# A change to a kernel

A Trainium2 kernel in raw Bass. Each change is traced through the code before it is run; then its result is given, and at the end why.

## The inputs

From the reference program:

~~~python
D_MODEL = 1024
BATCH = 1
SEQ = 1024
DEPTH = 1
DEC_BATCH = 8
DEC_SEQ = 4
PAST_LEN = 8192
PAGE_SIZE = 128
H_A = 4
HD_A = 128
D_A = H_A * HD_A
CONV_W = 4
GDN_CHUNK = 64
H_B = 4
DH_B = 64
D_B = H_B * DH_B
SGU_CHUNK = 128
H_C = 4
N_C = 64
D_C = H_C * N_C
RANK_W = 64
RANK_A = 64
RANK_G = 128
D_MIX = D_A + D_B + D_C
AB_SPLITS = (D_A, D_A, D_A, D_A, H_A, H_A, D_B, D_B)
C_SPLITS = (D_C, D_C, D_C, RANK_W, RANK_A, RANK_G)
C_OFF = sum(AB_SPLITS)
N_C_IN = sum(C_SPLITS)
N_IN = C_OFF + N_C_IN
N_GROUPS = 4
EXPERTS_PER_GROUP = 4
N_EXPERTS = N_GROUPS * EXPERTS_PER_GROUP
TOP_K_IN_GROUP = 2
D_FF_E = 512
NORM_EPS = 1e-6
LN_EPS = 1e-5
GN_EPS = 64e-5
kernel_name = "hymba_style_gdn_sgu_rwkv7_hmoe_step"
~~~

The reference program's inputs, by name, type and shape:

~~~text
x_prompt: float32 [1, 1024, 1024]
x_sample: float32 [8, 4, 1024]
state_gdn: float32 [1, 8, 4, 128, 128]
state_gdn_conv: float32 [1, 8, 3, 1536]
state_rwkv: float32 [1, 8, 4, 64, 64]
state_rwkv_shift: float32 [1, 8, 1024]
norm_mix: float32 [1, 1024]
norm_ffn: float32 [1, 1024]
norm_final: float32 [1024]
w_in: float32 [1, 1024, 3592]
gdn_conv_w: float32 [1, 4, 1536]
gdn_a_log: float32 [1, 4]
gdn_dt_bias: float32 [1, 4]
gdn_norm_w: float32 [1, 128]
sgu_ln_w: float32 [1, 256]
sgu_ln_b: float32 [1, 256]
sgu_w: float32 [1, 4, 128, 128]
sgu_b: float32 [1, 4, 128]
rwkv_mu: float32 [1, 1024]
rwkv_w0: float32 [1, 256]
rwkv_w_up: float32 [1, 64, 256]
rwkv_a0: float32 [1, 256]
rwkv_a_up: float32 [1, 64, 256]
rwkv_g_up: float32 [1, 128, 256]
rwkv_k_k: float32 [1, 256]
rwkv_k_a: float32 [1, 256]
rwkv_r_k: float32 [1, 4, 64]
rwkv_ln_w: float32 [1, 256]
rwkv_ln_b: float32 [1, 256]
w_out: float32 [1, 1024, 1024]
router_group_w: float32 [1, 1024, 4]
router_group_b: float32 [1, 4]
router_expert_w: float32 [1, 1024, 16]
router_expert_b: float32 [1, 16]
expert_w_gate: float32 [1, 16, 1024, 512]
expert_w_up: float32 [1, 16, 1024, 512]
expert_w_down: float32 [1, 16, 512, 1024]
~~~

## The kernel

This version passes the check below. Parts that the changes do not touch are left out, as marked.

~~~python
from contextlib import ExitStack
import math
import numpy as np
import concourse.bass as bass
from concourse import mybir
ds = bass.ds
F32 = mybir.dt.float32
U32 = mybir.dt.uint32
I32 = mybir.dt.int32
ALU = mybir.AluOpType
ACT = mybir.ActivationFunctionType
AX_X = mybir.AxisListType.X
P = 128
D = 1024
KD = D // P
SEQ = 1024
NT = SEQ // P
NB, TB = 8, 4
NS = NB * TB
NTOK = SEQ + NS
NEXT = NTOK + NB
TILES = NT + 1
CH = 352
H = 4
HA = 128
HC = 64
CW = 4
DA, DB, DC = H * HA, H * HC, H * HC
# ... lines 29 to 36 left out
ROWS = {}
_at = 0
for _n, _r in (("norm_mix", 8), ("norm_ffn", 8), ("gdn_conv_w", 48), ("rwkv_mu", 8), ("rwkv_w0", 2), ("rwkv_a0", 2),
               ("rwkv_k_k", 2), ("rwkv_k_a", 2), ("rwkv_r_k", 2), ("rwkv_ln_w", 2), ("rwkv_ln_b", 2),
               ("gdn_norm_w", 1)):
# ... lines 42 to 48 stand in the diff
FIN_SEMS = "w x0 x1 x2 x3 x4 x5 x6 x7 x8 ones rstd y out".split()
GATE_PE = {"columns": 1, "transposes": 2, "sums": 3, "rows": 4}
GATE_ACT = {"columns": 1, "exps": 2, "decays": 3, "rows": 4}
# ... lines 52 to 57 stand in the diff
ROUND = 1.5 * 2.0 ** 23
NE, NG, EPG, FF = 16, 4, 4, 512
# ... lines 60 to 66 left out
    def sb(self, name, *shape, dt=F32):
        return self.stack.enter_context(self.nc.sbuf_tensor(name, list(shape), dt))
def bc(ap, axis, n):
    u = ap.unsqueeze(axis)
    shape = list(u.shape)
    shape[axis] = n
    return u.to_broadcast(shape)
# ... lines 74 to 86 left out
def make_masks(pool, m, s):
# ... lines 88 to 127 left out
    g.nop().then_inc(s.masks, 1)
def build(nc, A, O, debug=None):
    with ExitStack() as root:
        root.enter_context(nc.allow_non_contiguous_dma(reason="small transposed parameters and state rows"))
        def sems(prefix, names):
            return Names(**{n: root.enter_context(nc.semaphore(prefix + n)) for n in names})
        s = Names(**{n: nc.alloc_semaphore(name="s_" + n) for n in SEMS})
        ps = root.enter_context(nc.psum_tensor("ps", [P, 8, 512], F32))
        C = Ctx(nc, root)
        m = Names()
        m.ident, m.ones, m.causal, m.blk64 = (C.sb(n, P, P) for n in ("ident", "ones", "causal", "blk64"))
# ... lines 139 to 142 left out
        vecs = C.sb("vecs", P, NROWS)
        m.omka = C.sb("one_minus_ka", P, 2)
# ... lines 145 to 152 left out
        Q = Ctx(nc, persist)
# ... lines 154 to 159 left out
        def vec(name, i=0, n=1):
            a = ROWS[name][0] + i
            return vecs[:, a:a + n]
        pre = [Q.sb(f"pre_{u}", P, 3 + SEQ + NB * (3 + TB)) for u in range(2)]
        kk = [pre[c][:, 0:NTOK] for c in range(2)]
        def place(name, off, *shape):
            with ExitStack() as area:
                if off:
                    area.enter_context(nc.sbuf_tensor("below_" + name, [P, off], F32))
                return area.enter_context(nc.sbuf_tensor(name, list(shape), F32))
        LATE = 14592
        vbn = place("vbn", 0, P, 2, NTOK)
        m.sguS = place("sgu_wT_sample", 2112, NS, H, NS)
# ... lines 173 to 176 left out
        hT = place("hT", 4032, P, KD, NEXT)
# ... lines 178 to 199 left out
        near_inv = {x: nc.dram_tensor(f"near_inverse_rows_{x}", [P, 32, 32], F32, kind="Internal").ap() for x in "AC"}
        gc_rows = nc.dram_tensor("log_decay_rows", [NT * H, P], F32, kind="Internal").ap()
        gc_sample = nc.dram_tensor("sample_log_decay_rows", [H, NS], F32, kind="Internal").ap()
        order = ["v0", "v1", "u0", "u1"] + [f"q{j}" for j in range(12)] + ["c2", "c3", "tails", "c6", "c7", "c0"] \
# ... lines 204 to 206 left out
        at = {b: n for n, b in enumerate(order)}
        weighted = [b for b in order if b[0] in "vuqcz"]
        base = {"v": COL_U + DB, "u": COL_U, "q": 0, "c": COL_C, "z": 3 * DA}
        rows = lambda i: P if i < NT else NS
# ... lines 211 to 213 left out
        rowtab = stage[0:NROWS, 0:P]
        cs_in = stage[0:NB * 3, 640:640 + 3 * DA]
        hp_in = stage[0:NB, 2176:2176 + D]
        x = [stage[:, 3200 + i * D:3200 + (i + 1) * D] for i in range(NT)] + [zg[:, 1, 0:D]]
        junk = zg[:, 0, 0:D]
        dg = [bb[:, 0, u * P:u * P + P] for u in range(2)]
        sguw = lw[:, 0, 0:H * P].rearrange("p (h n) -> p h n", h=H)
        last_rows = lw[0:1 + NB, 1, 0:D]
# ... lines 222 to 232 left out
        tails_rows = vbf[0:3 + NB * 3, 0:3 * DA]
# ... lines 234 to 240 stand in the diff
            u = at[b] % 2
# ... lines 242 to 250 stand in the diff
                def load_x(i):
                    src = A["x_prompt"][0, i * P:i * P + P, :] if i < NT else A["x_sample"].rearrange("b t d -> (b t) d")
                    sp.dma_start(x[i][0:rows(i), :], src).then_inc(x_in[i], 16)
# ... lines 254 to 259 left out
                load_w(0)
# ... lines 261 to 267 stand in the diff
                        (sgb[0:64, :, :], A["sgu_b"][0].rearrange("(c x) t -> x c t", x=2)[0].partition_broadcast(64)),
# ... lines 269 to 272 left out
                    sp.dma_start(dst, src).then_inc(s.small, 16)
                sp.wait_ge(s.wgz, 1)
                sp.dma_start(wg[:, :, 0:2 * H], A["w_in"][0, :, COL_GATE:COL_U].rearrange("(k p) c -> p k c", p=P)).then_inc(s.small, 16)
                def decays_in():
                    sp.wait_ge(s.gate_act, GATE_ACT["rows"])
                    sp.dma_start(gc_rows, gcr[:]).then_inc(s.gco, 16)
                    sp.dma_start(gc_sample, gcs[:]).then_inc(s.gco, 16)
                    sp.wait_ge(s.gco, 32)
                    for r in BLOCKS:
                        sp.dma_start(decA[r], gc_rows[:, r].partition_broadcast(32)).then_inc(s.decay_in, 16)
                def to_instances(x, n, rows, inv):
                    sp.wait_ge(s.near_rows, n)
                    sp.dma_start(near[x], rows[:]).then_inc(s.near_out, 16)
# ... lines 286 to 288 left out
                def norms_by_head(n):
                    sp.wait_ge(s.rs, n + 1)
                    sp.dma_start(norm_rows[n], acc[n][0:P:32, :]).then_inc(s.rs_out, 16)
                    sp.wait_ge(s.rs_out, 16 * (n + 1))
                    sp.wait_ge(s.rs_in, 16 * H * n)
                    for i in range(H):
                        sp.dma_start(spread[n][i], norm_rows[n, i].partition_broadcast(P)).then_inc(s.rs_in, 16)
                for j in range(2, len(weighted)):
                    b = weighted[j]
                    sp.wait_ge(s.pj, at[weighted[j - 2]] + 1)
# ... lines 299 to 307 left out
                    if b == "z0":
                        sp.wait_ge(s.invA, 1)
                        sp.dma_start(near_inv["A"], invA[:]).then_inc(s.near_out, 16)
# ... lines 311 to 313 left out
                    if b == "z2":
                        sp.wait_ge(s.invC, 1)
                        sp.dma_start(near_inv["C"], invC[:]).then_inc(s.near_out, 16)
# ... lines 317 to 319 left out
            def _(pool):
                make_ident(pool, m, s)
                pool.memset(wg[:], 0.0).then_inc(s.wgz, 1)
                make_masks(pool, m, s)
                for b in range(NB):
                    for h in range(H):
                        pool.dma_start(m.sguS[TB * b:TB * b + TB, h, TB * b:TB * b + TB],
                                       A["sgu_w"][0, h, 0:TB, 0:TB].rearrange("t s -> s t")).then_inc(s.samp_w, 16)
                pool.wait_ge(s.samp_w, 16 * NB * H)
                pool.tensor_tensor(m.sguS[:], m.sguS[:], bc(m.causal4[:], 1, H), ALU.mult).then_inc(s.sguS, 1)
                pool.wait_ge(s.shc, 2)
                pool.dma_start(O["shift_prompt"].rearrange("o b d -> (o b) d"), last_rows[0:1, :]).then_inc(s.shift_out, 16)
                pool.dma_start(O["shift_sample"].rearrange("o b d -> (o b) d"), last_rows[1:1 + NB, :]).then_inc(s.shift_out, 16)
# ... lines 333 to 345 left out
                pool.wait_ge(s.ev, at["tails"] + 1)
                pool.dma_start(O["gdn_conv_prompt"][0, 0], tails_rows[0:3, :]).then_inc(s.out_c, 16)
                pool.dma_start(O["gdn_conv_sample"].rearrange("o b j c -> (o b j) c"), tails_rows[3:27, :]).then_inc(s.out_c, 16)
                pool.wait_ge(s.shift_out, 32)
# ... lines 350 to 357 left out
            def _(pe):
                def scaled_tile(i):
                    n, b = rows(i), 4 + 2 * (i % 2)
                    pe.wait_ge(s.dg, i + 1)
                    if i >= 2:
                        pe.wait_ge(s.hT, i - 1)
                    for k in range(KD):
                        last = pe.matmul(ps[:, b + k // 4, (k % 4) * P:(k % 4) * P + n], x[i][0:n, k * P:k * P + P], dg[i % 2][0:n, 0:n],
                                         start=True, stop=True)
                    last.then_inc(s.xT, 1)
                def begin(b):
                    j = weighted.index(b)
                    pe.wait_ge(w_in[j % 2], 16 * (j // 2 + 1))
                    if at[b] >= 2:
                        pe.wait_ge(s.ev, at[b] - 1)
# ... lines 373 to 396 left out
                def last_tokens(half):
                    for k in range(4):
                        last = pe.transpose(ps[0:1 + NB, 7, k * P:k * P + P], hT[:, 4 * half + k, SEQ - 1:NTOK:TB], m.ident[:])
                    last.then_inc(s.shT, 1)
# ... lines 401 to 407 left out
                def mix(i):
                    t0, k, n = batches[i]
                    pe.wait_ge(s.vn, i + 1)
                    if i == 2:
                        pe.wait_ge(s.sguS, 1)
                    if i >= 1:
                        pe.wait_ge(s.vout, i)
                    w = sguT if n == P else m.sguS
                    for j in range(k):
                        for h in range(H):
                            last = pe.matmul(ps[64 * (h % 2):64 * (h % 2) + 64, 6 + j // 2, (j % 2) * 256 + (h // 2) * P:(j % 2) * 256 + (h // 2) * P + n],
# ... lines 419 to 427 stand in the diff
                chunk("v0", 0)
                for i in range(4, 7):
                    scaled_tile(i)
                pe.wait_ge(s.hT, 6)
                chunk("v0", 1)
# ... lines 433 to 439 stand in the diff
                    last = pe.transpose(ps[:, 3, 288 + NB * k:288 + NB * k + NB], hp_in[:, k * P:k * P + P], m.ident[0:NB, 0:NB])
                last.then_inc(s.setupT, 1)
                pe.wait_ge(s.hT, TILES)
# ... lines 443 to 449 stand in the diff
                last_tokens(0)
                columns("u0")
                pe.wait_ge(s.sgTd, 1)
                pe.wait_ge(s.shc, 1)
                pe.wait_ge(s.ev, at["v1"] + 1)
# ... lines 455 to 460 left out
                values(2)
# ... lines 462 to 468 stand in the diff
                            pe.matmul(ps[NS * c:NS * c + NS, 6, 0:256], wg[:, k, :], hT[:, k, 256 * c:256 * c + 256], start=(k == 0), stop=(k == KD - 1))
                    for k in range(KD):
                        last = pe.matmul(ps[0:NS, 6, 256:256 + NS], wg[:, k, :], hT[:, k, SEQ:NTOK], start=(k == 0), stop=(k == KD - 1))
# ... lines 472 to 488 left out
                for j in range(1, 12):
                    columns(f"q{j}", lambda c: log_decay_sums() if (j, c) == (10, 0) else log_decay_rows() if (j, c) == (11, 0) else None)
                    if j == 3:
                        pe.wait_ge(s.vc, 3)
                        pe.wait_ge(s.shc, 2)
# ... lines 494 to 504 left out
                def part(n, *cs):
                    def parts():
                        if n == 0 and cs[0] == 0:
                            pe.wait_ge(s.gate_act, GATE_ACT["rows"])
# ... lines 509 to 541 left out
                pe.wait_ge(s.ev, at["tails"] - 1)
# ... lines 543 to 550 left out
                for j, (wt, lo, hi, blk, c0) in enumerate((
                        (lora, 0, 64, 6, 0), (lora, 0, 64, 6, 1), (lora, 64, 128, 6, 0), (lora, 64, 128, 6, 1),
                        (gup, 0, 128, 7, 0), (gup, 0, 128, 7, 1))):
                    pe.wait_ge(s.ev, at[f"l{j}"] - 1)
# ... lines 555 to 561 left out
                def columns_z3(c):
                    if c == 0:
                        begin("z3")
                        pe.wait_ge(s.ev, at["z2"] + 1)
                    if c == 2:
                        pe.wait_ge(s.zte, 1)
                    for k in range(KD):
                        last = pe.matmul(ps[:, (4, 5, 4)[c], 0:CH], wbuf[weighted.index("z3") % 2][:, k, :], hT[:, k, c * CH:c * CH + CH],
                                         start=(k == 0), stop=(k == KD - 1))
                    last.then_inc(s.zt, 1)
# ... lines 572 to 588 stand in the diff
                    act.wait_ge(x_in[i], 16)
                    act.activation(junk[0:n, :], x[i][0:n, :], ACT.Square, accum_out=ssq[0:n, i, 0:1])
                    act.drain()
                    act.activation(ssq[0:n, i, 1:2], ssq[0:n, i, 0:1], ACT.Ln, scale=1.0 / D, bias=NORM_EPS)
                    act.drain()
                    act.activation(ssq[0:n, i, 0:1], ssq[0:n, i, 1:2], ACT.Exp, scale=-0.5).then_inc(s.rstd, 1)
                def out(b, dst, f, bias=0.0):
                    act.wait_ge(s.pj, at[b] + 1)
                    act.activation(dst.rearrange("p (a n) -> p a n", n=CH), pbank(b)[:, :, 0:CH], f, bias=bias).then_inc(s.ev, 1)
                def out_conv(j):
                    b, u = f"q{j}", j % 2
                    act.wait_ge(s.pj, at[b] + 1)
                    if j == 0:
                        act.wait_ge(s.vec, 1)
                    if j >= 2:
                        act.wait_ge(s.conv, j - 1)
                    act.activation(pre[u][:, 3:3 + 2 * CH].rearrange("p (a n) -> p a n", n=CH), pbank(b)[:, 0:2, 0:CH], ACT.Copy)
# ... lines 606 to 609 left out
                def out_shift(j):
                    b, n = f"c{j}", shift_order.index(j)
                    buf, bufS = shift[n % 2], shiftS[n % 2][:]
                    act.wait_ge(s.pj, at[b] + 1)
# ... lines 614 to 620 left out
                def squares(n):
                    act.wait_ge(s.shift_out, 32)
# ... lines 623 to 627 left out
                def square(c):
                    act.wait_ge(s.kr, c + 1)
                    act.wait_ge(s.rs_out, 32)
# ... lines 631 to 655 left out
                for j in range(12):
# ... lines 657 to 684 left out
                    if j == 10:
                        act.wait_ge(s.gate_pe, GATE_PE["rows"])
# ... lines 687 to 700 left out
                act.wait_ge(s.pj, at["tails"] + 1)
# ... lines 702 to 718 left out
                act.wait_ge(s.pj, at["l5"] + 1)
# ... lines 720 to 733 left out
                prompt.act_first(act)
# ... lines 735 to 740 left out
                prompt.act_tiles(act, out_z3)
                prompt.act_last(act)
            @block.vector
            def _(dve):
                for u in range(2):
                    dve.memset(pre[u][:, 0:3], 0.0)
# ... lines 747 to 756 stand in the diff
                    if i >= 2:
                        dve.wait_ge(s.xT, i - 1)
                    dve.tensor_scalar(dg[i % 2][0:n, 0:n], m.ident[0:n, 0:n], ssq[0:n, i, 0:1], None, ALU.mult).then_inc(s.dg, 1)
                def channels(i):
                    n, b = rows(i), 4 + 2 * (i % 2)
                    dve.wait_ge(s.xT, i + 1)
                    dve.tensor_tensor(hT[:, :, tokens(i):tokens(i) + n], ps[:, b:b + 2, :].rearrange("p a (k n) -> p (a k) n", n=P)[:, :, 0:n],
# ... lines 764 to 769 stand in the diff
                    channels(i)
# ... lines 771 to 776 stand in the diff
                dve.wait_ge(s.sgT, 1)
                dve.tensor_tensor(sguT[:], ps[:, 6, :].rearrange("p (h t) -> p h t", h=H), bc(m.causal[:], 1, H), ALU.mult).then_inc(s.sgTd, 1)
                def last_tokens(half):
                    dve.wait_ge(s.shT, half + 1)
                    dve.tensor_copy(last_rows[:, half * 512:half * 512 + 512], ps[0:1 + NB, 7, :]).then_inc(s.shc, 1)
# ... lines 782 to 787 left out
                def centre(i):
                    t0, k, n = batches[i]
                    src = ps[0:n, 6:8, :].rearrange("p a (h d) -> p (a h) d", d=HC)[:, 0:k * H, :]
# ... lines 791 to 796 left out
                    dve.tensor_tensor(c3, src, bc(mu, 2, HC), ALU.subtract).then_inc(s.vc, 1)
# ... lines 798 to 811 left out
                def gate(i):
# ... lines 813 to 815 left out
                    for c in range(2):
                        o = tmp.rearrange("p t h d -> p (t h d)")[:, c * 512:c * 512 + k * n]
                        src = ps[:, 6:8, :].rearrange("p a (j c n) -> p (a j) c n", j=2, c=2)[:, 0:k, c, 0:n]
# ... lines 819 to 827 left out
                def conv(j):
                    u = j % 2
                    dve.wait_ge(s.ev, at[f"q{j}"] + 1)
# ... lines 831 to 846 left out
                def shifted(j):
                    buf, bufS = shift[shift_order.index(j) % 2], shiftS[shift_order.index(j) % 2][:]
                    dve.wait_ge(s.ev, at[f"c{j}"] + 1)
# ... lines 850 to 916 left out
                def early_decays(e):
# ... lines 918 to 920 left out
                    if e == 2:
                        dve.wait_ge(s.pj, at["tails"] + 1)
# ... lines 923 to 942 left out
                conv(0)
# ... lines 944 to 950 stand in the diff
                scale(2)
# ... lines 952 to 979 left out
                dve.wait_ge(s.ev, at["l3"] + 1)
                for c in range(2):
                    dve.scalar_tensor_tensor(kc_part, bb[:, c, :], vec("rwkv_k_a", c), cb[:, 2 + c, :], ALU.mult, ALU.mult)
                    dve.drain()
                    dve.scalar_tensor_tensor(cb[:, 2 + c, :], cb[:, 2 + c, :], m.omka[:, c:c + 1], kc_part, ALU.mult, ALU.add).then_inc(s.kc, 1)
# ... lines 985 to 1011 left out
                dve.wait_ge(s.pj, at["l5"] + 1)
# ... lines 1013 to 1015 left out
                prompt.dve_first(dve)
                prompt.dve_tiles(dve)
# ... lines 1018 to 1024 stand in the diff
                      weight=F.sb("slot_weights", P, TABLE), first=F.sb("first_slot", P, NE + 4 + RING, dt=U32))
# ... lines 1026 to 1039 stand in the diff
        return place("p_" + name, at_end[0] - (math.prod(shape[1:]) + 7 & ~7), *shape)
    MR, LB = sb("MR", P, H, 2, P), sb("LB", P, H, P)
# ... lines 1042 to 1061 left out
    gq, at, KR = [gq0, gq1], [at0, at1], [KR0, KR1]
# ... lines 1063 to 1075 left out
    def pool_tiles(pool):
# ... lines 1077 to 1084 left out
        def keys(e):
            pool.wait_ge(s.e123, e + 1)
            if e == 0:
                pool.wait_ge(pr.bk, 1)
# ... lines 1089 to 1107 left out
        pool.wait_ge(pr.near_out, NEAR_OUT["inverse_A"])
        decays(0)
        pool.wait_ge(pr.mixd, 8)
# ... lines 1111 to 1113 left out
        pool.wait_ge(pr.pj, z3 - 1)
# ... lines 1115 to 1143 left out
                pool.tensor_tensor(rk[:], rk[:], bc(g.vec("rwkv_r_k", 0, 2), 2, P), ALU.mult).then_inc(s.bon, 1)
# ... lines 1145 to 1497 left out
    def dve_tiles(dve):
# ... lines 1499 to 1512 left out
        for t in range(-1, NT):
# ... lines 1514 to 1558 left out
            def gated():
                dve.wait_ge(s.sqo, now)
                dve.scalar_tensor_tensor(g.zg[:, :, cols(t)], bank(6), g.vec("gdn_norm_w"), g.zg[:, :, cols(t)], ALU.mult, ALU.mult).then_inc(s.og, 1)
# ... lines 1562 to 1604 left out
    def decay_rows(sp, e):
        sp.dma_start(gq[e % 2][:], gc_rows[e * H:e * H + H, :].partition_broadcast(P)).then_inc((s.gq0, s.gq1)[e % 2], 16)
    def sp_first(sp):
        sp.wait_ge(pr.near_gram, 1 + NT)
        decay_rows(sp, 0)
    def sp_tiles(sp):
        for e in range(NT):
            if e == 0:
                sp.wait_ge(s.nz, 1)
                sp.wait_ge(pr.near_out, NEAR_OUT["inverse_A"])
                sp.wait_ge(pr.near_out, NEAR_OUT["inverse_C"])
# ... lines 1616 to 1618 left out
            for x in "AC":
                for b, r in enumerate(BLOCKS):
                    sp.dma_start(TTs[x][e % 2][r, b % 2], near_inv[x][32 * b + 4 * e:32 * b + 4 * e + 4].rearrange("h c i -> c h i")).then_inc(
                        (s.near0, s.near1)[e % 2], 16)
            if e == 1:
                sp.wait_ge(pr.zt, 3)
# ... lines 1625 to 1628 left out
        S_in, z_in, _ = sample_views(g)
        sp.wait_ge(s.trv, NT)
# ... lines 1631 to 1636 stand in the diff
            for q in range(2):
                sp.dma_start(z_in[r, q, :, h // 2, r], A["state_rwkv"][0, 4 * q:4 * q + 4, h].rearrange("b v k -> v b k")).then_inc(early.z, 16)
        for h in range(H):
            sp.dma_start(S_in[h], A["state_gdn"][0, :, h].rearrange("b k v -> k b v")).then_inc(early.s, 16)
    def act_last(act):
        act.wait_ge(s.Sup, NT)
        act.dma_start(O["gdn_prompt"][0, 0].rearrange("h k v -> k h v"), S[:]).then_inc(early.final, 16)
        act.wait_ge(s.fin, 1)
        for x in range(2):
            r = slice(64 * x, 64 * x + 64)
            act.dma_start(O["rwkv_prompt"][0, 0].rearrange("(c x) v k -> x v c k", x=2)[x], Zp[r, :, r]).then_inc(early.final, 16)
    return Names(pool_tiles=pool_tiles, pe_tiles=pe_tiles, act_first=act_first, act_tiles=act_tiles, act_last=act_last, dve_first=dve_first,
                 dve_tiles=dve_tiles, sp_first=sp_first, sp_tiles=sp_tiles)
TAIL_SEMS = """zeros xo i4 gql mk mkc zt zc scan aex e123 krb krk eg kqd dtp dexp gA gAd kdc gC gCd tokc tt1 fl t1 yl ym wl tt2 X xq Xc xc vn pp vnew pc
o y on ysc yn oT bon yT sout tokm vm sc dS Sup dz zadd zdec zo zof st_out w x0 x1 wr wrn out x2 h2 h2p hT hTd h2o0 h2o1 lp lpc lg lgd rs chosen tot rank
exd ex row rw slot id table once""".split()
def sample_views(g):
    S = [g.qkv[:, 8 + h, 0:SEQ].rearrange("p (b v) -> p b v", b=NB) for h in range(H)]
    zin = g.lw[:, :, 0:SEQ].rearrange("p q (b c k) -> p q b c k", b=4, c=2)
    Z = g.cb[:, 4:6, 0:SEQ].rearrange("p q (b c k) -> p q b c k", b=4, c=2)
    return S, zin, Z
def mixed_rows(g):
    return [g.zg[:, k, :] for k in range(4)] + [g.ub[:, k, :] for k in range(2)] + [g.cb[:, 6 + k, :] for k in range(2)]
# ... lines 1660 to 1666 stand in the diff
    tokm = g.bb[:, 1, 0:SEQ].rearrange("p (x b v) -> p x b v", x=2, b=NB)
    h2T = [g.kk[u][:, 0:D].rearrange("p (k n) -> p k n", k=KD) for u in range(2)]
    h2 = [g.cb[:, u, 0:D] for u in range(2)]
    mix = mixed_rows(g)
    sm = slice(SEQ, NTOK)
    order = list(range(NT - 1)) + [NT, NT - 1]
    rows = lambda i: P if order[i] < NT else NS
    where = lambda i: sm if order[i] == NT else slice(order[i] * P, order[i] * P + P)
    LAST = TILES - 1
# ... lines 1676 to 1683 stand in the diff
        gmx, den = (T.sb(k, P, TILES) for k in ("r_gmax", "r_den"))
        top = T.sb("r_top_logits", P, 2, TILES)
        better = T.sb("r_better", P, TILES * (1 + NG), EPG)
        place = T.sb("r_place", P, 2, TILES, NG + NE)
        before_t = T.sb("r_chosen_before", P, TILES - 1, NE)
        valid = route.valid
# ... lines 1690 to 1698 left out
        quad, back = T.sb("column_group", P, 1), T.sb("rows_behind", P, 1)
        fours = T.sb("r_fours", P, 1)
# ... lines 1701 to 1707 stand in the diff
        l4 = T.sb("lev1_by_head", NS, H, NS)
        mk = T.sb("s_masks", P, 171)
# ... lines 1710 to 1713 left out
        gch, eg, egn = (wide(a).rearrange("p (h n) -> p h n", h=H) for a in range(5, 8))
        tok = g.cb[:, 2, 0:192].rearrange("p (x k) -> p x k", x=3)
# ... lines 1716 to 1722 stand in the diff
        el = T.sb("s_chunk_decay", P, 2, NB)
# ... lines 1724 to 1726 left out
        r = [slice(64 * (h % 2), 64 * (h % 2) + 64) for h in range(H)]
# ... lines 1728 to 1734 stand in the diff
        parts = ((0, NT - 1), (NT - 1, TILES))
        counts, totals, table, table4 = ps[:, 6, 0:TILES * NE], ps[:, 3, 0:NE], ps[:, 4, 0:TABLE], ps[:, 5, 0:TABLE]
        table_w = ps[:, 7, 128:128 + TABLE]
        once = place[0:2 * ROWS_SLOT].rearrange("p c t n -> p (c t n)")[:, 0:TABLE]
        i4 = route.i4
        by_group = lambda a: a.rearrange("p h n -> p (h n)")
        with nc.Block() as block:
            @block.sync
            def _(sp):
# ... lines 1744 to 1757 stand in the diff
                    sp.dma_start(sum_rows[where(i), :], x_tile(i)).then_inc(s.xo, 16)
                for i in range(6):
                    out_rows(i)
                    if i == 0:
# ... lines 1762 to 1768 stand in the diff
                out_rows(6)
                out_rows(7)
                sp.wait_ge(s.zof, 1)
                for h in range(H):
                    for a in range(2):
                        sp.dma_start(O["rwkv_sample"][0, 4 * a:4 * a + 4, h].rearrange("b v k -> v b k"), zin[r[h], a, :, h // 2, r[h]]).then_inc(s.st_out, 16)
# ... lines 1775 to 1777 left out
                load_gate_up(sp, A, wgu[0], 0, moe_sems.g0)
                sp.wait_ge(s.st_out, 16 * 3 * H)
                load_down(sp, A, wd[0], 0, moe_sems.d0)
                sp.wait_ge(s.h2o0, 16 * ((TILES + 1) // 2))
                sp.wait_ge(s.h2o1, 16 * (TILES // 2))
                sp.wait_ge(s.xo, 16 * (TILES + 2))
            @block.gpsimd
            def _(pool):
# ... lines 1786 to 1807 left out
                pool.tensor_tensor(windows(qbm[:]), by_seq(g.qkv[:, 0:4, sm]), by_seq(eg), ALU.mult).then_inc(s.kqd, 1)
# ... lines 1809 to 1819 left out
                for h in range(H):
                    zz = Z[r[h], :, :, h // 2, r[h]]
# ... lines 1822 to 1824 left out
                for c in range(2):
                    of_c = slice(c * TILES, c * TILES + TILES)
                    pool.tensor_tensor(Aid[:, of_c, 0:ROWS_SLOT], Arow[:, of_c], behind[:], ALU.mult).then_inc(s.id, 1)
            @block.tensor
            def _(pe):
                def project(i, half, ks=range(KD)):
                    n = rows(i)
                    if i >= 1 and ks[0] == 0:
                        pe.wait_ge(s.x2, 2 * (i - 1) + half + 1)
# ... lines 1834 to 1837 left out
                def transposes(i, halves=(0, 1)):
# ... lines 1839 to 1841 left out
                    elif i >= 1:
                        pe.wait_ge(s.hT, i)
# ... lines 1844 to 1918 left out
                def grams_c():
# ... lines 1920 to 1924 left out
                    for y in range(3):
                        for h in range(H):
                            src = KB[r[h], h // 2, y, :] if y < 2 else g.cb[r[h], 4 + h // 2, sm]
# ... lines 1928 to 2087 left out
            def _(act):
# ... lines 2089 to 2188 left out
                for a, (t0, t1) in enumerate(parts):
                    act.wait_ge(s.exd, a + 1)
                    act.activation(route.exps[:, t0:t1], route.exps[:, t0:t1], ACT.Exp).then_inc(s.ex, 1)
            @block.vector
            def _(dve):
                def residual(i, half):
                    n = rows(i)
                    if i:
                        dve.wait_ge(s.out, 2 * i + half - 1)
                    else:
                        dve.wait_ge(pre.out, half + 1)
                    x = x_tile(i)[:, half * 512:half * 512 + 512]
                    dve.tensor_tensor(x, x, ps[0:n, half, :], ALU.add).then_inc(s.x2, 1)
                def logits(i):
                    n, t = rows(i), order[i]
# ... lines 2204 to 2207 left out
                    last = dve.tensor_tensor_scan(ac[:, j, :], m.reset4[:], g.lw[:, j, sm], 0.0, ALU.mult, ALU.add)
                last.then_inc(s.scan, 1)
# ... lines 2210 to 2216 stand in the diff
                    dve.memset(ring_at[:, a:a + 1], (RING + 1.0) / 2 - 1 - a)
                for c in range(4):
# ... lines 2219 to 2222 left out
                dve.memset(wr[:, :, W:32], 0.0)
# ... lines 2224 to 2232 left out
                dve.tensor_scalar(spare[:], iota[:, 0:ROWS_SLOT], 4.0, 4.0 * NTOK, ALU.mult, ALU.add)
                dve.tensor_scalar(quad[:], quad[:], 1.0 - 4.0 * ROWS_SLOT, 4.0 * (NTOK + P - 1), ALU.mult, ALU.add)
# ... lines 2235 to 2237 left out
                dve.drain()
# ... lines 2239 to 2245 stand in the diff
                dve.drain()
                dve.wait_ge(s.gql, 16 * (H + 1))
                dve.tensor_scalar(at, gct, GC, 0.0, ALU.subtract, ALU.min).then_inc(s.dtp, 1)
                dve.wait_ge(s.dexp, 1)
                dve.tensor_tensor(at, at, RW[:, NS:2 * NS], ALU.mult)
                dve.drain()
                dve.wait_ge(s.gA, 1)
                dve.scalar_tensor_tensor(LT[:, 0, :], ps[:, 5, 32:64], BETA, at, ALU.mult, ALU.mult)
                dve.tensor_tensor(atq, ps[:, 5, 0:32], at, ALU.mult).then_inc(s.gAd, 1)
                residual(0, 1)
# ... lines 2256 to 2258 left out
                dve.tensor_tensor(LB, ps[:, 6, 96:128], RW[:, NS:2 * NS], ALU.mult).then_inc(s.gCd, 1)
                dve.drain()
# ... lines 2261 to 2266 stand in the diff
                residual(1, 1)
# ... lines 2268 to 2273 stand in the diff
                dve.tensor_tensor(TT2, TT1, ps[:, 4, 128:192].rearrange("p (x n) -> p x n", x=2), ALU.subtract).then_inc(s.tt2, 1)
                residual(2, 1)
                residual(3, 0)
# ... lines 2277 to 2279 left out
                residual(3, 1)
# ... lines 2281 to 2286 left out
                residual(4, 0)
                logits(2)
                residual(4, 1)
# ... lines 2290 to 2313 left out
                for h in range(H):
                    zz = Z[r[h], :, :, h // 2, r[h]]
# ... lines 2316 to 2442 left out
def experts(nc, A, O, s, f, ps, m, g, route, h2_rows, sum_rows):
    with ExitStack() as st:
        T = Ctx(nc, st)
# ... lines 2446 to 2450 left out
        xr, xT = (T.sb(n, P, KD, ROWS_SLOT) for n in ("slot_raw_T", "slot_T"))
# ... lines 2452 to 2706 left out
~~~

## The check

Each version is built for the chip and then run in the instruction-level simulator with its race detector on. The run must end, and the outputs must be finite and agree with the reference within bounds. A version can fail by a data race, a semaphore race, a deadlock, NaN or inf, wrong values, a read of memory that it has not written, or a refusal by the build. The simulator fills memory that was never written with NaN and refuses most reads of bytes that still belong to an earlier tile. The race detector takes semaphore waits and drains, with what follows from them, as order. Queue order serves between TensorE's matmuls and transposes, except in the row-tile case below; on another engine it does not order a compute instruction's write after an earlier compute instruction's read, whatever the distance. It also counts as data races, when nothing orders them, two engines on one PSUM bank and 32-partition quadrant, reads included; two matmuls from different row tiles of one tiling mode into one bank and quadrant; and two Pool instructions in which different Q7 cores both read or both write the same 16 partitions, the cores being counted from each operand's start partition. A wait on an engine's compute instruction covers its earlier compute instructions. Most reads of SBUF or PSUM bytes last written under another tensor's name are refused, padding included.

## Change 1, to the kernel above

~~~diff
--- before.py
+++ after.py
@@ -42,7 +42,7 @@
     ROWS[_n] = (_at, _r)
     _at += _r
 NROWS = _at
-SEMS = """ident masks wgz sguS rows cs sw small samp_w x0 x1 x2 x3 x4 x5 x6 x7 x8 rstd dg xT hT vec setupT sgT sgTd shT shc shift_out rs_out rs_in
+SEMS = """ident masks wgz sguS rows cs small samp_w x0 x1 x2 x3 x4 x5 x6 x7 x8 rstd dg xT hT vec setupT sgT sgTd shT shc shift_out rs_out rs_in
 w0 w1 pj ev vT vc var vr vn mix vout rows_out conv silu tails out_c sq nrm nrm_ln rs nrm_done mixd drv kr kc gate_pe gate_act gate_dve gco bk zt zte
 decay_in decay near_exp near_gram near_read near_rows near_out near_in invA invC esc ekr""".split()
 MOE_SEMS = "g0 g1 g2 d0 d1 d2 r0 r1 r2 r3 st ix xg xTp xT gu silu he hT down acc y0 y1 y2 y3".split()
@@ -52,6 +52,7 @@
 GATE_DVE = {"inputs": 1, "ready": 2, "sums": 3, "decays": 4}
 NEAR_OUT = {"rows_A": 16, "inverse_A": 32, "rows_C": 48, "inverse_C": 64}
 ROWS_SLOT, SLOTS, RING = 32, 96, 4
+RESIDUAL_AT, ROUTE_SIZE = 2496, 448
 SPARE = ROWS_SLOT * RING
 ROUNDS = (SLOTS + 1) // RING + 1
 TABLE = ROUNDS * RING + RING
@@ -234,7 +235,6 @@
         gt = vbf[:, 3 * DA:3 * DA + 256 + NS]
         by_bank = lambda a: a.rearrange("p (e x) n -> p x e n", x=2)
         batches = [(0, 4, P), (4, 4, P), (NT, 1, NS)]
-        nrow_dmas = len(ROWS)
         def smp(buf, off, w, lo, hi):
             return buf[:, off:off + NB * w].rearrange("p (b t) -> p b t", t=w)[:, :, lo:hi]
         def pbank(b):
@@ -242,9 +242,10 @@
             return ps[:, 3 * u:3 * u + 3, :]
         g = Names(qkv=qkv, zg=zg, ub=ub, cb=cb, lw=lw, bb=bb, kk=kk, vec=vec, g_all=g_all, beta_all=beta_all,
                             gcum=gcum, kdf=kdf, gl_all=gl_all, glS=glS)
-        early = sems("pre_", "zz z s w out final".split())
+        x_first = place("residual_first", RESIDUAL_AT + NT * D, P, D)
+        early = sems("pre_", "zz z s w x0 out final".split())
         prompt_sems = Names(**{n: nc.alloc_semaphore(name="tp_" + n) for n in PROMPT_SEMS})
-        prompt = prompt_stage(place, LATE, nc, A, O, prompt_sems, s, at["z3"] + 1, early, ps, m, g, gc_rows, near_inv)
+        prompt = prompt_stage(place, LATE, x_first, nc, A, O, prompt_sems, s, at["z3"] + 1, early, ps, m, g, gc_rows, near_inv)
         with nc.Block() as block:
             @block.sync
             def _(sp):
@@ -261,7 +262,19 @@
                 for i in range(4, TILES):
                     load_x(i)
                 load_w(1)
-                sp.dma_start(sguw, A["sgu_w"][0].rearrange("h t s -> t h s")).then_inc(s.sw, 16)
+                for n, (r0, r) in ROWS.items():
+                    src = A[n]
+                    if n == "gdn_conv_w":
+                        src = src.rearrange("o j (b p) -> (o j b) p", p=P)
+                    elif n == "rwkv_r_k":
+                        src = src.rearrange("o (r a) n -> (o r) (a n)", a=2)
+                    else:
+                        src = src.rearrange("o (r p) -> (o r) p", p=P)
+                    if n != "norm_mix":
+                        sp.dma_start(rowtab[r0:r0 + r, :], src).then_inc(s.cs, 16)
+                sp.dma_start(cs_in, A["state_gdn_conv"].rearrange("o b j c -> (o b j) c")).then_inc(s.cs, 16)
+                sp.dma_start(hp_in, A["state_rwkv_shift"][0]).then_inc(s.cs, 16)
+                sp.dma_start(sguw, A["sgu_w"][0].rearrange("h t s -> t h s")).then_inc(s.small, 16)
                 for dst, src in (
                         (lnwb[:, 0, :], A["sgu_ln_w"][0].partition_broadcast(P)),
                         (lnwb[:, 1, :], A["sgu_ln_b"][0].partition_broadcast(P)),
@@ -419,9 +432,12 @@
                                              vc[0:n, t0 + j, h, :], w[0:n, h, :], start=True, stop=True)
                     last.then_inc(s.mix, 1)
                 pe.wait_ge(s.ident, 1)
-                pe.wait_ge(s.rows, 16 * nrow_dmas)
-                pe.transpose(ps[:, 3, 0:NROWS], rowtab, m.ident[0:NROWS, 0:NROWS]).then_inc(s.setupT, 1)
-                for i in range(4):
+                for k in range(16):
+                    pe.matmul(ps[:, 2, 0:P], m.ident[:], m.ident[:], start=True, stop=True)
+                scaled_tile(0)
+                pe.wait_ge(s.rows, 16)
+                pe.transpose(ps[:, 3, 0:KD], rowtab[0:KD], m.ident[0:KD, 0:KD]).then_inc(s.setupT, 1)
+                for i in range(1, 4):
                     scaled_tile(i)
                 begin("v0")
                 pe.wait_ge(s.hT, 3)
@@ -433,7 +449,8 @@
                 for i in range(7, TILES):
                     scaled_tile(i)
                 pe.wait_ge(s.vec, 2)
-                pe.wait_ge(s.cs, 32)
+                pe.wait_ge(s.cs, 16 * (len(ROWS) + 1))
+                pe.transpose(ps[:, 3, 352:352 + NROWS], rowtab, m.ident[0:NROWS, 0:NROWS])
                 for b in range(12):
                     pe.transpose(ps[:, 3, 24 * b:24 * b + 24], cs_in[:, b * P:b * P + P], m.ident[0:24, 0:24])
                 for k in range(KD):
@@ -443,7 +460,7 @@
                 pe.wait_ge(s.hT, TILES + 1)
                 chunk("v0", 2).then_inc(s.pj, 1)
                 columns("v1")
-                pe.wait_ge(s.sw, 16)
+                pe.wait_ge(s.small, 16 * 11)
                 for h in range(H):
                     last = pe.transpose(ps[:, 6, h * P:h * P + P], sguw[:, h, :], m.ident[:])
                 last.then_inc(s.sgT, 1)
@@ -462,7 +479,7 @@
                 last_tokens(1)
                 g_p = g_all[:, 0:NT, :].rearrange("p t h -> p (t h)")
                 def gate_columns():
-                    pe.wait_ge(s.small, 16 * 10)
+                    pe.wait_ge(s.small, 16 * 11)
                     pe.wait_ge(s.vout, 3)
                     for k in range(KD):
                         for c in range(4):
@@ -572,17 +589,7 @@
                 prompt.pe_tiles(pe, columns_z3)
             @block.scalar
             def _(act):
-                for n, (r0, r) in ROWS.items():
-                    src = A[n]
-                    if n == "gdn_conv_w":
-                        src = src.rearrange("o j (b p) -> (o j b) p", p=P)
-                    elif n == "rwkv_r_k":
-                        src = src.rearrange("o (r a) n -> (o r) (a n)", a=2)
-                    else:
-                        src = src.rearrange("o (r p) -> (o r) p", p=P)
-                    act.dma_start(rowtab[r0:r0 + r, :], src).then_inc(s.rows, 16)
-                act.dma_start(cs_in, A["state_gdn_conv"].rearrange("o b j c -> (o b j) c")).then_inc(s.cs, 16)
-                act.dma_start(hp_in, A["state_rwkv_shift"][0]).then_inc(s.cs, 16)
+                act.dma_start(rowtab[0:KD, :], A["norm_mix"].rearrange("o (r p) -> (o r) p", p=P)).then_inc(s.rows, 16)
                 act.preload_act_table_set(LNEXP)
                 def stats(i):
                     n = rows(i)
@@ -747,10 +754,6 @@
                 dve.memset(st4[:], 1.0)
                 dve.drain()
                 dve.sem_inc(s.vec, 1)
-                dve.wait_ge(s.setupT, 1)
-                dve.tensor_copy(vecs[:], ps[:, 3, 0:NROWS]).then_inc(s.vec, 1)
-                dve.drain()
-                dve.tensor_scalar(m.omka[:], vec("rwkv_k_a", 0, 2), -1.0, 1.0, ALU.mult, ALU.add)
                 def diagonal(i):
                     n = rows(i)
                     dve.wait_ge(s.rstd, i + 1)
@@ -764,6 +767,9 @@
                                       bc(vec("norm_mix", 0, KD), 2, n), ALU.mult).then_inc(s.hT, 1)
                 dve.wait_ge(s.ident, 1)
                 diagonal(0)
+                dve.wait_ge(s.setupT, 1)
+                dve.tensor_copy(vecs[:, 0:KD], ps[:, 3, 0:KD]).then_inc(s.vec, 1)
+                dve.drain()
                 for i in range(TILES):
                     if i + 1 < TILES:
                         diagonal(i + 1)
@@ -771,6 +777,9 @@
                 for u in range(2):
                     dve.memset(shift[u][:, 0:1], 0.0)
                 dve.wait_ge(s.setupT, 2)
+                dve.tensor_copy(vecs[:, KD:NROWS], ps[:, 3, 352 + KD:352 + NROWS])
+                dve.drain()
+                dve.tensor_scalar(m.omka[:], vec("rwkv_k_a", 0, 2), -1.0, 1.0, ALU.mult, ALU.add)
                 dve.tensor_copy(hT[:, :, NTOK:NEXT], ps[:, 3, 288:288 + KD * NB].rearrange("p (k b) -> p k b", b=NB))
                 dve.tensor_copy(cst[:].rearrange("p a b -> p (a b)"), ps[:, 3, 0:12 * 24]).then_inc(s.hT, 1)
                 dve.wait_ge(s.masks, 1)
@@ -944,7 +953,7 @@
                 centre(2)
                 last_tokens(1)
                 conv(1)
-                dve.wait_ge(s.small, 16 * 10)
+                dve.wait_ge(s.small, 16 * 11)
                 scale(0)
                 conv(2)
                 scale(1)
@@ -1018,7 +1027,6 @@
         nc.clear_and_free_semaphores(list(prompt_sems.values()) + list(s.values()))
         nc.all_engine_barrier()
         F = Ctx(nc, root)
-        xy = F.sb("residual", P, TILES, D)
         route = Names(w=F.sb("choice_weights", P, 2, TILES), token=F.sb("slot_rows", P, TABLE, dt=U32),
                       idx=F.sb("gather_rows", P, RING, dt=U32), exps=F.sb("choice_exps", P, TILES, NG + 1), valid=F.sb("valid_sample_row", P, 1),
                       i4=F.sb("ident_by_head", 2 * NS, H, NS),
@@ -1026,14 +1034,14 @@
         h2_rows = nc.dram_tensor("h2_rows", [NTOK + SPARE, D], F32, kind="Internal").ap()
         sum_rows = nc.dram_tensor("sum_rows", [NTOK + SPARE, D], F32, kind="Internal").ap()
         moe_sems = sems("e_", MOE_SEMS)
-        output_stage(nc, A, O, sems("o_", TAIL_SEMS), early, moe_sems, ps, m, g, xy, route, h2_rows, sum_rows, gc_sample)
+        output_stage(nc, A, O, sems("o_", TAIL_SEMS), early, moe_sems, ps, m, g, x_first, route, h2_rows, sum_rows, gc_sample)
         experts(nc, A, O, moe_sems, sems("f_", FIN_SEMS), ps, m, g, route, h2_rows, sum_rows)
         if debug:
             debug(nc, locals())
 PROMPT_SEMS = """init gq0 gq1 scan aex e123 el rkb krk dtp dexp kqd gram lta0 ltA atT tokT tokc gramK evK gramB lb0 lb1 near0 near1 nz nT
 YA YC mA mC UA UC uA uC tfA tfC trv vtok trk kdec ks X xq xc pp pc vn vnew dz y1 yc z zp dS o sqo og Sup osum rs ymu yd sqy yvar yrs bon xb bv odA odC
 stT fin""".split()
-def prompt_stage(place, late, nc, A, O, s, pr, z3, early, ps, m, g, gc_rows, near_inv):
+def prompt_stage(place, late, x_first, nc, A, O, s, pr, z3, early, ps, m, g, gc_rows, near_inv):
     at_end = [0]
     def sb(name, *shape):
         at_end[0] += math.prod(shape[1:]) + 7 & ~7
@@ -1631,6 +1639,7 @@
         sp.wait_ge(s.trk, NT)
         sp.wait_ge(s.kqd, NT)
         sp.dma_start(g.qkv[:, 0:KD, 0:D], A["w_out"][0].rearrange("(k p) d -> p k d", p=P)).then_inc(early.w, 16)
+        sp.dma_start(x_first[:], A["x_prompt"][0, 0:P]).then_inc(early.x0, 16)
         sp.wait_ge(early.zz, 1)
         for h in range(H):
             r = slice(64 * (h % 2), 64 * (h % 2) + 64)
@@ -1660,7 +1669,7 @@
 def row_choice_views(g):
     n, ub, bb = 2 * TILES, *(b[:].rearrange("p a n -> p (a n)") for b in (g.ub, g.bb))
     return ub[:, 0:n * ROWS_SLOT].rearrange("p (a n) -> p a n", n=ROWS_SLOT), bb[:, 0:n * TABLE].rearrange("p (a n) -> p a n", n=TABLE)
-def output_stage(nc, A, O, s, pre, moe_sems, ps, m, g, xy, route, h2_rows, sum_rows, gc_sample):
+def output_stage(nc, A, O, s, pre, moe_sems, ps, m, g, x_first, route, h2_rows, sum_rows, gc_sample):
     wo = g.qkv[:, 0:KD, 0:D]
     S, zin, Z = sample_views(g)
     vm = g.bb[:, 0, 0:SEQ].rearrange("p (b v) -> p b v", b=NB)
@@ -1676,8 +1685,12 @@
     W = NG + NE
     with ExitStack() as st:
         T = Ctx(nc, st)
+        kbm, pairs_of = T.sb("s_k_windows", P, H, 36 * NB), T.sb("pairs_of_choices", P, 2 * TILES, ROWS_SLOT)
+        wr = T.sb("w_router", P, KD, 32)
+        T.sb("up_to_residual", P, RESIDUAL_AT - ROUTE_SIZE - H * 36 * NB - 2 * TILES * ROWS_SLOT - KD * 32)
+        xy = T.sb("residual", P, NT, D)
+        T.sb("under_residual_first", P, D)
         ssq = T.sb("ffn_ssq", P, TILES, 2)
-        wr = T.sb("w_router", P, KD, 32)
         part = T.sb("logit_parts", P, P)
         rb = T.sb("router_bias", P, NG + NE)
         L = T.sb("logits", P, TILES, NG + NE)
@@ -1701,7 +1714,6 @@
         by_ring, ring_at = T.sb("r_slots_by_ring", P, RING), T.sb("r_ring_offsets", P, RING)
         behind = T.sb("rows_from_spare", P, TILES, ROWS_SLOT)
         spare = T.sb("spare_rows", P, ROWS_SLOT)
-        pairs_of = T.sb("pairs_of_choices", P, 2 * TILES, ROWS_SLOT)
         Aid = g.ub[:].rearrange("p a n -> p (a n)")[:, 2 * TILES * ROWS_SLOT:6 * TILES * ROWS_SLOT].rearrange("p (a n) -> p a n", n=2 * ROWS_SLOT)
         den = T.sb("r_choice_den", P, TILES)
         Arow, Bcol = row_choice_views(g)
@@ -1716,7 +1728,7 @@
         XC, PC, yc, yn = (g.cb[:, 2, 192 + a * HC:256 + a * HC] for a in range(4))
         LT, tl, TT1, T1, Ym, TT2, MR = (g.cb[:, 2, 448 + a * 64:512 + a * 64].rearrange("p (x n) -> p x n", x=2) for a in range(7))
         LB, at, atq, gct = (g.cb[:, 2, 896 + a * NS:928 + a * NS] for a in range(4))
-        kbm, qbm = T.sb("s_k_windows", P, H, 36 * NB), T.sb("s_q_windows", P, H, 36 * NB)
+        qbm = T.sb("s_q_windows", P, H, 36 * NB)
         krm = T.sb("s_kr_windows", P, 2, 2, 36 * NB)
         KR, KB = T.sb("s_KR", P, 2, 2, NS), T.sb("s_KB", P, 2, 2, NS)
         ac, ax, e2 = (T.sb("s_" + k, P, 2, NS) for k in ("acum", "aexc", "e_minus"))
@@ -1728,7 +1740,7 @@
         by_seq = lambda a: a.rearrange("p x (b t) -> p x b t", t=TB)
         windows = lambda a: a.rearrange("p x (b w) -> p x b w", w=36)[:, :, :, 0:TB]
         def x_tile(i):
-            return xy[0:NS, NT, :] if order[i] == NT else xy[:, order[i], :]
+            return xy[0:NS, 0, :] if order[i] == NT else xy[:, order[i], :] if order[i] else x_first[:]
         def xT_of(i, a):
             return ps[:, (4 if i == LAST else 2) + a, :].rearrange("p (k n) -> p k n", n=P)
         logit_bank = lambda i: 7 if i == LAST else 2
@@ -1744,14 +1756,14 @@
                 sp.dma_start(gch, gc_sample.partition_broadcast(P)).then_inc(s.gql, 16)
                 for h in range(H):
                     sp.dma_start(gct[q[h], :], gc_sample[h, :].partition_broadcast(NS)).then_inc(s.gql, 16)
-                sp.dma_start(xy[:, 0:2, :], A["x_prompt"][0, 0:2 * P].rearrange("(t p) d -> p t d", p=P)).then_inc(s.x0, 16)
+                sp.dma_start(xy[:, 1, :], A["x_prompt"][0, P:2 * P]).then_inc(s.x0, 16)
                 sp.dma_start(wr[:, :, 0:NG], A["router_group_w"][0].rearrange("(k p) c -> p k c", p=P)).then_inc(s.wr, 16)
                 sp.dma_start(wr[:, :, NG:NG + NE], A["router_expert_w"][0].rearrange("(k p) c -> p k c", p=P)).then_inc(s.wr, 16)
                 sp.dma_start(rb[:, 0:NG], A["router_group_b"][0].partition_broadcast(P)).then_inc(s.wr, 16)
                 sp.dma_start(rb[:, NG:NG + NE], A["router_expert_b"][0].partition_broadcast(P)).then_inc(s.wr, 16)
                 sp.wait_ge(pre.final, 16 * 3)
                 sp.dma_start(xy[:, 2:NT, :], A["x_prompt"][0, 2 * P:SEQ].rearrange("(t p) d -> p t d", p=P)).then_inc(s.x1, 16)
-                sp.dma_start(xy[0:NS, NT, :], A["x_sample"].rearrange("b t d -> (b t) d")).then_inc(s.x1, 16)
+                sp.dma_start(xy[0:NS, 0, :], A["x_sample"].rearrange("b t d -> (b t) d")).then_inc(s.x1, 16)
                 def out_rows(i):
                     sp.wait_ge(s.h2, i + 1)
                     sp.dma_start(h2_rows[where(i), :], h2[i % 2][0:rows(i), :]).then_inc((s.h2o0, s.h2o1)[i % 2], 16)
@@ -1762,7 +1774,7 @@
                         sp.wait_ge(s.zeros, 1)
                         for spare_of in (h2_rows, sum_rows):
                             sp.dma_start(spare_of[NTOK:NTOK + SPARE, :].rearrange("(r p) d -> p r d", p=ROWS_SLOT),
-                                         bc(xy[NS:2 * NS, NT, :], 1, RING)).then_inc(s.xo, 16)
+                                         bc(xy[NS:2 * NS, 0, :], 1, RING)).then_inc(s.xo, 16)
                 sp.wait_ge(s.Sup, 2)
                 for h in range(H):
                     sp.dma_start(O["gdn_sample"][0, :, h].rearrange("b k v -> k b v"), S[h]).then_inc(s.st_out, 16)
@@ -2210,7 +2222,6 @@
                 for j in range(2):
                     last = dve.scalar_tensor_tensor(srk[:, j, :], g.cb[:, j, sm], g.vec("rwkv_r_k", j), g.cb[:, 2 + j, sm], ALU.mult, ALU.mult)
                 last.then_inc(s.bon, 1)
-                dve.memset(xy[NS:2 * NS, NT, :], 0.0).then_inc(s.zeros, 1)
                 dve.memset(pairs_of[:], 0.0)
                 dve.memset(before_t[:, 0], 0.0)
                 for a in range(RING):
@@ -2239,7 +2250,7 @@
                 dve.tensor_tensor(behind[:], bc(ids[:], 2, ROWS_SLOT), bc(spare[:], 1, TILES), ALU.subtract)
                 dve.drain()
                 dve.tensor_scalar(behind[:, NT, :], behind[:, NT, :], valid[:], None, ALU.mult)
-                dve.wait_ge(s.x0, 16)
+                dve.wait_ge(pre.x0, 16)
                 residual(0, 0)
                 dve.wait_ge(s.mk, 1)
                 dve.tensor_copy(mk[:], ps[:, 4, 0:171]).then_inc(s.mkc, 1)
@@ -2261,6 +2272,7 @@
                 dve.tensor_tensor(tl, LT, bc(LEV0, 1, 2), ALU.mult)
                 dve.drain()
                 dve.tensor_tensor(TT1, bc(EYE, 1, 2), tl, ALU.subtract).then_inc(s.tt1, 1)
+                dve.wait_ge(s.x0, 16)
                 residual(1, 0)
                 dve.wait_ge(s.wr, 16 * 4)
                 dve.tensor_tensor(wr[:], wr[:], bc(g.vec("norm_ffn", 0, KD), 2, 32), ALU.mult).then_inc(s.wrn, 1)
@@ -2268,6 +2280,7 @@
                 dve.wait_ge(s.yl, 1)
                 dve.tensor_tensor(Ym, ps[:, 4, 64:128].rearrange("p (x n) -> p x n", x=2), bc(FM, 1, 2), ALU.mult).then_inc(s.ym, 1)
                 dve.wait_ge(s.x1, 32)
+                dve.memset(xy[NS:2 * NS, 0, :], 0.0).then_inc(s.zeros, 1)
                 residual(2, 0)
                 logits(0)
                 dve.wait_ge(s.wl, 1)
~~~

### Trace

1. The hunks, in order.
- `SEMS` loses `sw`. `RESIDUAL_AT, ROUTE_SIZE = 2496, 448` is added and `nrow_dmas` removed.
- `x_first` is placed at word 2496 + 8192; `early` gains `x0`.
- SP takes over the row DMAs except `norm_mix`, plus `cs_in` and `hp_in`, all on `s.cs`; `sguw` moves to `s.small`.
- PE gains 16 matmuls into bank 2, runs `scaled_tile(0)` first, and transposes 8 rows into bank 3.
- PE waits `s.cs` 208 and transposes all of `rowtab` into bank 3 at column 352.
- Three waits become `s.small` 176.
- ACT keeps only the `norm_mix` DMA on `s.rows`.
- The DVE copy into `vecs` is split in two; `m.omka` moves later.
- `xy` moves from `F` to `T` with NT tiles; `kbm`, `pairs_of` and `wr` are reordered and two fillers are added.
- SP loads `x_first` in the prompt stage on `early.x0`.
- Sample rows and zero rows move to `xy[:, 0]`; `s.x0` carries tile 1 only; the memset moves after `s.x1`.

2. Semaphore counts. `ROWS` has 12 entries. SP issues 11 of them plus 2 state DMAs on `s.cs`: 13 × 16 = 208, and the wait is `16 * (len(ROWS) + 1)` = 208, the full count. `s.rows` receives one DMA and is awaited at 16. `s.small` had 10 DMAs and now has 11; the three printed waits ask for 176. The Trainium skill's "DMA: Bandwidth & Descriptors" says that two DMAs in flight on one semaphore can fill each other's count; these waits are all totals. Other waits on these semaphores, if any, lie in left-out lines.

3. Can the earlier PE wait on `s.small` 176 block? The last such DMA follows `sp.wait_ge(s.wgz, 1)`, which Pool raises right after `make_ident`, before any wait on PE. SP issues all 11 before the `weighted` loop that waits on `s.pj`. No cycle forms.

4. Start-up order. PE: `s.ident`, 16 matmuls, then `scaled_tile(0)` waits `s.dg` 1. Besides `s.ident` 1, DVE `diagonal(0)` needs only `s.rstd` 1 from ACT `stats(0)`, and it now precedes `dve.wait_ge(s.setupT, 1)`. PE then waits `s.rows` 16, transposes and raises `setupT` to 1. DVE copies `vecs[:, 0:KD]` (`s.vec` becomes 2), drains, runs `diagonal(1)`, then `channels(0)`, which reads `vec("norm_mix", 0, KD)`, columns 0 to 7. That `drain` orders the read. Trip 4 waits `s.dg` 5 and `s.hT` 3; trip 8 waits `s.dg` 9 and `s.hT` 7, both as before.

5. Bank 2. The added matmuls read `m.ident` after its wait, in fp32, with `start=True`. Nothing reads the result. The next printed owner is `pbank("v0")`, banks 0 to 2, written by later TensorE instructions, which queue order covers. The body of `chunk` is left out.

6. Bank 3. NROWS = 8 + 8 + 48 + 8 + 7 × 2 + 1 = 87. The new transpose fills columns 352 to 438, inside 512. `cs_in` uses 0 to 287 and `hp_in` 288 to 351, so the ranges are disjoint. Could PE write the bank while DVE reads columns 0 to 7? `pe.wait_ge(s.vec, 2)` stands before the second batch. DVE reads the batch after `s.setupT` 2, raised by the last transpose, which covers the earlier ones. `columns("v1")` reuses banks 3 to 5 only after `s.hT` reaches `TILES + 1` = 10, raised by the `cst` copy, which comes after the `vecs` copy on DVE.

7. Late `vecs` columns. All 87 rows of `rowtab` are written before the full transpose: rows 0 to 7 under `s.rows`, the rest under `s.cs`. `m.omka` reads columns of `rwkv_k_a` after `dve.drain()`. `s.vec` 2 no longer announces columns 8 to 86. The other printed readers (`rwkv_k_a`, `gdn_norm_w`, `rwkv_r_k`, `norm_ffn`) all run after waits on `s.pj` or `s.ev`, and the first `s.pj` increment follows the `s.hT` 10 wait. So they are ordered.

8. Layout of the output stage. ROUNDS = 97 // 4 + 1 = 25, TABLE = 104. The `route` tiles hold 18, 104, 4, 45, 1, 128, 104 and 24 words, 428 in sum, against the constant 448. Rounded up to 8 words, as the kernel's `+ 7 & ~7` does, they give 24 + 104 + 8 + 48 + 8 + 128 + 104 + 24 = 448, which agrees. Then `kbm` spans 448 to 1600, `pairs_of` to 2176, `wr` to 2432, the filler of 64 words to 2496, `xy` to 10688, and `under_residual_first` to 11712. That last range equals the range of `x_first`, provided `F` starts at the base `place` uses; those lines are left out. Growth is 11712 − 9664 − 1984 = 64 words per partition.

9. The `x_first` DMA in the prompt stage. `hT` spans 4032 to 4032 + 8 × 1064 = 12544, so words 10688 to 11712 lie inside it. Can the DMA overwrite `hT` under a reader? The last printed reader is `columns_z3`, which raises `s.zt` three times. `sp_tiles` has `sp.wait_ge(pr.zt, 3)` at `e == 1`, before the new DMA, and that wait covers all earlier PE reads. The offsets of the prompt tiles are left out.

10. Names. Tile 0 is written as `residual_first` and read through `x_first[:]` only, after `dve.wait_ge(pre.x0, 16)`. `under_residual_first` has no reader. `early` is not among the cleared semaphores. `x_tile(1)` is `xy[:, 1]`, awaited by `s.x0` 16 before `residual(1, 0)`. With `order` = 0..6, 8, 7, `x_tile(7)` is `xy[0:32, 0]` and `x_tile(8)` is `xy[:, 7]`, both under `s.x1` 32.

11. Final-state DMAs. `S` and `Zp` may still be read until `pre.final` reaches 48. `xy[:, 0]` (2496 to 3520) and `xy[:, 2:NT]` are loaded after that wait, and the memset of partitions 32 to 63 follows `s.x1` 32, which implies it. Writes without it now land in 448 to 2432 and 3520 to 4544. The old unguarded load covered only 0 to 2048. Where `S` and `Zp` sit is left out; the printed lines show no overlap.

12. Later `s.zeros`. SP waits for it after `out_rows(0)`, having already issued both `s.x1` DMAs. Of this stage's SP DMAs, DVE waits before the memset on `s.gql`, `s.x0`, `s.wr` and `s.x1`, all issued earlier, so these waits close no cycle. The zero DMA reads partitions 32 to 63, which the memset wrote, and `residual(7, ·)` touches only partitions 0 to 31.

13. Experts. Its tiles now begin at word 448 and overlap `xy`. SP ends the output stage on `s.xo` 176, after every DMA that reads `xy` or `x_first`, and `experts` takes no `xy`.

14. Weighing. No printed line gives a certain fault. The open points are unseen offsets: prompt tiles under `x_first`, and `S` or `Zp` under `wr` or `xy[:, 1]`, each a possible data race. The riskiest new access is the `x_first` DMA over `hT`, closed by `sp.wait_ge(pr.zt, 3)`. The version is expected to pass.

Verdict before the run: it passes the check (chance of passing: 77 in 100).

### Result

The version passed the check.

## Why change 1 passed

A near version read memory that it had not written, or went out of bounds:

~~~text
RuntimeError: Attempt to read data for sbuf tensor residual (id: 212) accessed memory that's potentially conflicting with
  - residual_first (line 170, 
~~~

From that version to this one:

~~~diff
--- before.py
+++ after.py
@@ -1035,5 +1035,5 @@
         sum_rows = nc.dram_tensor("sum_rows", [NTOK + SPARE, D], F32, kind="Internal").ap()
         moe_sems = sems("e_", MOE_SEMS)
-        output_stage(nc, A, O, sems("o_", TAIL_SEMS), early, moe_sems, ps, m, g, route, h2_rows, sum_rows, gc_sample)
+        output_stage(nc, A, O, sems("o_", TAIL_SEMS), early, moe_sems, ps, m, g, x_first, route, h2_rows, sum_rows, gc_sample)
         experts(nc, A, O, moe_sems, sems("f_", FIN_SEMS), ps, m, g, route, h2_rows, sum_rows)
         if debug:
@@ -1670,5 +1670,5 @@
     n, ub, bb = 2 * TILES, *(b[:].rearrange("p a n -> p (a n)") for b in (g.ub, g.bb))
     return ub[:, 0:n * ROWS_SLOT].rearrange("p (a n) -> p a n", n=ROWS_SLOT), bb[:, 0:n * TABLE].rearrange("p (a n) -> p a n", n=TABLE)
-def output_stage(nc, A, O, s, pre, moe_sems, ps, m, g, route, h2_rows, sum_rows, gc_sample):
+def output_stage(nc, A, O, s, pre, moe_sems, ps, m, g, x_first, route, h2_rows, sum_rows, gc_sample):
     wo = g.qkv[:, 0:KD, 0:D]
     S, zin, Z = sample_views(g)
@@ -1689,5 +1689,6 @@
         wr = T.sb("w_router", P, KD, 32)
         T.sb("up_to_residual", P, RESIDUAL_AT - ROUTE_SIZE - H * 36 * NB - 2 * TILES * ROWS_SLOT - KD * 32)
-        xy = T.sb("residual", P, TILES, D)
+        xy = T.sb("residual", P, NT, D)
+        T.sb("under_residual_first", P, D)
         ssq = T.sb("ffn_ssq", P, TILES, 2)
         part = T.sb("logit_parts", P, P)
@@ -1740,5 +1741,5 @@
         windows = lambda a: a.rearrange("p x (b w) -> p x b w", w=36)[:, :, :, 0:TB]
         def x_tile(i):
-            return xy[0:NS, 0, :] if order[i] == NT else xy[:, order[i] or NT, :]
+            return xy[0:NS, 0, :] if order[i] == NT else xy[:, order[i], :] if order[i] else x_first[:]
         def xT_of(i, a):
             return ps[:, (4 if i == LAST else 2) + a, :].rearrange("p (k n) -> p k n", n=P)
~~~

The weak point is tile 0 of the residual. It is loaded before its stage's tiles exist, by `sp.dma_start(x_first[:], A["x_prompt"][0, 0:P])`, under the name `residual_first`, into words 2496 + 8192 = 10688 to 11712. The deciding rule is the check's own and the message applies it: most reads of bytes last written under another tensor's name are refused.

In the near version `residual` had `TILES` = 9 tiles, and `xy[:, order[i] or NT, :]` sent tile 0 to slot 8, words 10688 to 11712 by the layout of step 8. The bytes were the right ones but the name was wrong, so the message sets `residual` against `residual_first`. It names no instruction; the reader is likely `residual(0, 0)` on VectorE. On the chip those bytes would likely hold the loaded rows (not run).

Here `x_first` is passed into `output_stage`, and `x_tile` ends in `if order[i] else x_first[:]`, so writer and reader share a name. `xy` shrinks to `NT` tiles, and `under_residual_first` only reserves the range. `dve.wait_ge(pre.x0, 16)` orders the read. In the kernel before the change, tile 0 was both loaded and read through `xy`, so the names matched there.

The trace in hindsight. Step 10 decided it: tile 0 is written and read as `residual_first`. Step 11 is false in part. The counts 208, 87, 428, 448, 10688, 11712 and 12544 recompute. Step 8 assumed the allocator's base and 8-word padding; the near message shows that `residual` and `residual_first` overlap, not that the words match exactly. Step 2 inferred the 10 `s.small` DMAs from the old wait. Steps 5, 7, 9, 11 and 13 rested on left-out lines. Step 11's list of writes without the `pre.final` wait is false: `rb` is loaded before that wait and lies above word 11712, and before the change `wr` and `rb` were already loaded without it. Step 14 ranked the load over `hT` riskiest, while the near version broke on naming. The pass clears, for the simulator, the doubts about prompt tiles, `S` and `Zp`.

To carry over. When a load is hoisted into an earlier stage through a tensor placed at a fixed offset, check that later reads of those bytes use that same tensor, and that the later stage only reserves the range.
